# A change to a kernel

A Trainium2 kernel in raw Bass. Each change is traced through the code before it is run; then its result is given, and at the end why.

## The inputs

From the reference program:

~~~python
D_MODEL = 1024
BATCH = 1
SEQ = 512
DEPTH = 1
D_CONV = 1024
CONV_K = 31
D_RNN = 1280
LRU_HEADS = 16
LRU_BLOCK = D_RNN // LRU_HEADS
LRU_CONV_K = 4
LRU_C = 8.0
D_FF = ((int(math.ceil(8 * D_MODEL / 3)) + 255) // 256) * 256
IN_SPLITS = (2 * D_CONV, D_RNN, D_RNN, D_MODEL, D_MODEL)
D_IN = sum(IN_SPLITS)
EPS = 1e-6
D_FF_2 = 2816
N_MOD = 9
GLA_HEADS = 4
GLA_DK = D_MODEL // 2
GLA_DV = D_MODEL
GLA_HK = GLA_DK // GLA_HEADS
GLA_HV = GLA_DV // GLA_HEADS
GLA_RANK = 16
GLA_TAU = 16.0
GLA_CHUNK = 64
FOX_HEADS = 16
FOX_HD = D_MODEL // FOX_HEADS
FOX_W = FOX_HEADS * FOX_HD
Q_BLOCK = 128
SPLITS = (GLA_DK, GLA_DK, GLA_DV, GLA_RANK, GLA_DV, FOX_W, FOX_W, FOX_W, FOX_HEADS, D_MODEL, D_MODEL)
IN_COLS = 2 * GLA_DK + 2 * GLA_DV + GLA_RANK + 3 * FOX_W + FOX_HEADS + 2 * D_MODEL
_drawn_inputs = setup_inputs
def setup_inputs(seed=0):
    out = dict(first_inputs(seed))
    for name, value in second_inputs(seed + 1).items():
        if name != "x":
            out[name + "_2"] = value
    return out
def setup_inputs(seed=0):
    import zlib
    import numpy as np
    out = dict(_drawn_inputs(seed))
    spreads = {}
    factors = {'norm1_g': 4.742,
     'b_in': 2.683,
     'conv_dw_b': 10.443,
     'conv_ln_g': 28.54,
     'conv_ln_b': 29.64,
     'conv_b_out': 20.989,
     'lru_conv_b': 3.307,
     'lru_ba': 29.467,
     'lru_bx': 25.29,
     'norm2_g': 11.569,
     'norm_f_g': 2.668,
     'g_post_2': 3.064,
     'b_a_2': 4.912,
     'b_f_2': 52.408,
     'g_gla_2': 64.879,
     'w_pb_2': 4.3}
    for name, (base, spread) in spreads.items():
        noise = np.random.default_rng([zlib.crc32(name.encode()), seed]).standard_normal(out[name].shape)
        drawn = base * np.exp(spread * noise) if base else spread * noise
        out[name] = __import__('jax').numpy.asarray(drawn.astype(out[name].dtype))
    for name, factor in factors.items():
        out[name] = (out[name] * factor).astype(out[name].dtype)
    return out
~~~

## The kernel

This version passes the check below. Parts that the changes do not touch are left out, as marked.

~~~python
from contextlib import ExitStack
import concourse.bass as bass
from concourse import mybir
F32 = mybir.dt.float32
F32R = mybir.dt.float32r
I32 = mybir.dt.int32
U8 = mybir.dt.uint8
ACT = mybir.ActivationFunctionType
ALU = mybir.AluOpType
AX_X = mybir.AxisListType.X
ds = bass.ds
P = 128
T = 512
D = 1024
KD = D // P
# ... lines 16 to 20 left out
FA, FB = 12, 10
# ... lines 22 to 24 left out
FOX_HEADS, FOX_HD = 16, 64
# ... lines 26 to 33 left out
def make_plan():
    ffn = lambda n: [(f"gu{n}a", 4 * FA, 2 * FA), (f"dn{n}a", k_panels(FA, KD), KD),
# ... lines 36 to 65 left out
FILL_A = {n: 8 * i for i, n in enumerate(["h1", "u2", "hf1", "hf2", "hmix2", "ob", "hf3"])}
FILL_B = {}
# ... lines 68 to 70 left out
    FILL_B[_n] = _b
    _b += _c
NORM = {n: i for i, n in enumerate(["n1", "ln", "n2", "nf", "post1", "post2", "post3"])}
# ... lines 74 to 84 left out
def build(nc, stream, ada, xT, cols_d, consts_d, masks_d, wa2_d, out, spill_ga, spill_gb, spill_rv):
    ctx = ExitStack()
    with ctx:
        def sb(name, shape, dt=F32):
            return ctx.enter_context(nc.sbuf_tensor(name, shape, dt))
        def sem(name):
            return ctx.enter_context(nc.semaphore(name))
# ... lines 92 to 94 left out
        a_hi = sb("a_hi", [P, KD, T], F32R)
        a_lo = sb("a_lo", [P, KD, T], F32R)
        b_hi = sb("b_hi", [P, FA, T], F32R)
        b_lo = sb("b_lo", [P, FA, T], F32R)
# ... lines 99 to 104 left out
        sq = sb("sq", [P, 2, T])
        tmp = sb("tmp", [P, 2, T])
# ... lines 107 to 111 left out
        mods = sb("mods", [P, 72])
# ... lines 113 to 119 left out
        def col(name, k):
            at, n = COLS[name]
            return cols[:, at + k:at + k + 1] if isinstance(k, int) else cols[:, ds(k + at, 1)]
        def tiles(at, n):
            return G[:, at:at + n * T].rearrange("p (n t) -> p n t", t=T)
        X = tiles(X0, KD)
# ... lines 126 to 135 left out
        SIL = tiles(KD * T + 3 * D, 2)
# ... lines 137 to 147 left out
        RESET, LOW = sq[:, 0, :], sq[:, 1, :]
# ... lines 149 to 154 left out
        FHL, FLO = b_lo[:, 9, :], b_lo[32:48, 10, :]
        GA2, GB2 = tiles(12 * T, KD), tiles(B0, KD)
        QH = [tiles(8 * T, 4)[:, 0:2, :], tiles(B0 + 4 * T, 4)[:, 0:2, :]]
        KH = [tiles(8 * T, 4)[:, 2:4, :], tiles(B0 + 4 * T, 4)[:, 2:4, :]]
        ROWS, FROWS = [slice(0, 64), slice(64, 128)], [slice(64, 96), slice(32, 64)]
        def gb2(m):
            return GB2[:, (m + 4) % 8, :]
        def pa_out(m):
            return tiles(B0 + 8 * T, 3)[:, m, :] if m < 3 else tiles(8 * T, 4)[:, m - 3, :] if m < 7 else sq[:, 0, :]
# ... lines 164 to 169 stand in the diff
        pair = ctx.enter_context(nc.psum_tensor("bank6", [P, 2 * T], F32))
        bank += [pair[:, 0:T], pair[:, T:2 * T]]
        ADA_ACC = pair[:, :]
        AUX, BCAST = bank[4], bank[5]
        A5 = [G[:, S0 + j * T:S0 + (j + 1) * T] for j in (6, 7, 8)] + [XR[:, KR, LPAD:X_ST], a5[:, :]]
        IG = [AUX[:, :], BCAST[:, :], G[:, S0 + 5 * T:S0 + 6 * T], sq[:, 0, :], sq[:, 1, :]]
        SQUARED, SCANNED = bank[6][:, :], bank[7][:, :]
        def conv_banks(m):
            return (AUX[:, :], BCAST[:, :]) if m in (1, 3) else (bank[6][:, :], bank[7][:, :])
# ... lines 179 to 184 left out
        a_val, a_hi_w, opa = sem("a_val"), sem("a_hi_w"), sem("opa")
        b_val, b_hi_w, opb = sem("b_val"), sem("b_hi_w"), sem("opb")
        ld_x = [sem(f"ld_x_{i}") for i in range(4)]
        ld_c, ld_m, ld_w2, ld_ga, ld_x2 = (sem(f"ld_{n}") for n in ("c", "m", "w2", "ga", "x2"))
        ld_g2, ld_b2 = ([sem(f"ld_{n}2_{i}") for i in range(2)] for n in "gb")
        vchain = sem("vchain")
# ... lines 191 to 196 stand in the diff
        conv_added = sem("conv_added")
        mean_summed = sem("mean_summed")
        st_ready = sem("st_ready")
        bc_ready = sem("bc_ready")
        x_ready, scaled_y, root_out, x_pool = (sem(n) for n in ("x_ready", "scaled_y", "root_out", "x_pool"))
        x_odd, odd_scaled, even_scaled = (sem(n) for n in ("x_odd", "odd_scaled", "even_scaled"))
# ... lines 203 to 236 left out
            def next(self, ins):
                self.n += 1
                ins.then_inc(self.s, 1)
                self.eng.wait_ge(self.s, self.n if self.i is None else self.i * self.per + self.n)
# ... lines 241 to 252 left out
        def wait_used(eng, name, i, s):
            eng.wait_ge(used, i * per_turn(name)[0] + (PLAN[name][0] + s + 1 + SRING))
# ... lines 255 to 261 left out
        def wait_evac(eng, name, i, j):
            t = tile_no(name, j)
            eng.wait_ge(evac[t % 4], i * per_turn(name)[1] + (t // 4 + 2))
        def bank_of(name, j):
            return bank[tile_no(name, j) % 4]
        def evac_of(name, j):
            return evac[tile_no(name, j) % 4]
        block = ctx.enter_context(nc.Block())
        @block.sync
        def _(sp):
# ... lines 272 to 284 left out
            def ada_run(gu, mod0, turns):
                base = PLAN[gu][0] + 8
                with sp.Fori(0, turns) as i:
                    for s in range(8):
                        load(base, i, s)
                        if s == 0 and mod0 == 0:
                            sp.wait_ge(used, PLAN["mix"][0] + 2 + SRING)
# ... lines 292 to 304 left out
            for k in (0, 1, 2, 6, 3, 4, 7, 5):
# ... lines 306 to 309 left out
                sp.dma_start(out[:, k, :], X[:, k, :]).then_inc(out_done, 16)
            sp.wait_ge(out_done, 16 * KD)
        @block.gpsimd
        def _(pool):
            def low(i, s):
                pool.wait_ge(hi_done, i * 8 + (s + 1))
                pool.tensor_tensor(wlo[:, s % SRING, :], raw[:, s % RING, :], whi[:, s % SRING, :].bitcast(F32),
                                   ALU.subtract).then_inc(lo_done, 1)
# ... lines 318 to 325 left out
            def add_up(norm, k):
                pool.wait_ge(sq_ready, 8 * norm + k + 1)
                if k == 1:
                    pool.tensor_tensor(SQ_ACC, sq[:, 0, :], sq[:, 1, :], ALU.add).then_inc(sq_summed, 2)
                else:
                    pool.wait_ge(sq_summed, 8 * norm + k)
                    pool.tensor_tensor(SQ_ACC, SQ_ACC, sq[:, k % 2, :], ALU.add).then_inc(sq_summed, 1)
            pool.wait_ge(const_ready, 1)
            def add_odd(b, k):
                pool.wait_ge(odd_scaled, 4 * b + k // 2 + 1)
                pool.tensor_tensor(X[:, k, :], X[:, k, :], CROSS[:, k // 2 % 2, :], ALU.add).then_inc(x_odd, 1)
# ... lines 337 to 378 left out
            for j in range(2):
                pool.wait_ge(scaled_y, j + 1)
                pool.wait_ge(root_out, 1)
                pool.tensor_tensor(GSQ[:, j, :], GSQ[:, j, :], sq[:, 0, :], ALU.mult).then_inc(x_pool, 1)
                pool.wait_ge(x_pool, 2 * j + 1)
                pool.tensor_tensor(X[:, KD - 2 + j, :], X[:, KD - 2 + j, :], GSQ[:, j, :], ALU.add).then_inc(x_pool, 1)
        @block.scalar
        def _(act):
            own = Steps(act, achain)
            def split(name, i, s):
# ... lines 389 to 394 left out
                act.activation(whi[:, p % SRING, :], raw[:, p % RING, :], ACT.Copy).then_inc(hi_done, 1)
            def tick(name, i, s, n=2):
                for x in range(s, s + n):
                    split(name, i, x + AHEAD)
            def square(norm, k, value):
                if 8 * norm + k - 1 > 0:
                    act.wait_ge(sq_summed, 8 * norm + k - 1)
                act.activation(sq[:, k % 2, :], value, ACT.Square).then_inc(sq_ready, 1)
            def first_square(k, value):
                act.activation(SQ_FIRST[:, k, :], value, ACT.Square).then_inc(sq_ready, 1)
            def weighted_square(b, m):
                if m > 2:
                    act.wait_ge(gsq_added, 7 * b + m - 2)
                act.activation(GSQ[:, m % 2, :] if m else bank[7][:, :], Y[:, m, :], ACT.Square, scale=derived[:, 3 + b, m:m + 1])\
                   .then_inc(gsq_ready, 1)
            def round_a(fill, val, shift=None, name=None):
                between = {0: (0,), 5: (1, 2), 6: (3, 4)} if name in ("qka", "gu3a") else {0: (0,), 5: (1,), 6: (2,), 7: (3,)}
                for k in range(KD):
                    for x in between.get(k, ()):
                        tick(name, 0, x, 1)
                    act.wait_ge(a_val, val + k + 1)
                    if shift is None:
                        act.activation(a_hi[:, k, :], tmp[:, k % 2, :], ACT.Copy).then_inc(a_hi_w, 1)
                    else:
                        value = tmp[:, k % 2, :] if name == "gu2a" else bank[4][:, :]
                        act.activation(a_hi[:, k, :], value, ACT.Identity, bias=shift(k)).then_inc(a_hi_w, 1)
            def packed_tick(name, m, K):
                lo, hi = -(-m * K // 4), -(-(m + 1) * K // 4)
                tick(name, 0, lo, hi - lo)
            def wide_tick(name, i, j, begun=0):
                tick(name, i, *((begun, 5 - begun) if j == 0 else (4 + j, 1)))
            def ffn_gates(name, turns, begun=0):
                if begun:
                    gates_turn(name, 0, begun)
                with act.Fori(1 if begun else 0, turns) as i:
                    gates_turn(name, i)
# ... lines 431 to 436 stand in the diff
                       .then_inc(evac_of(name, 2 * pr), 1)
                    wide_tick(name, i, 2 * pr + 1)
                    wait_evac(act, name, i, 2 * pr + 1)
                    act.activation(b_hi[:, ds(i * 2 + pr, 1), :].rearrange("p a t -> p (a t)"), tmp[:, pr, :],
                                   ACT.Copy).then_inc(b_hi_w, 1)
            def ffn_down(name, K, norm, copy):
                for m in range(KD):
                    packed_tick(name, m, K)
                    if copy:
                        wait_used(act, name, 0, ((m + 1) * K - 1) // 4)
                        act.activation(Y[:, m, :], bank_of(name, m)[:, :], ACT.Copy).then_inc(evac_of(name, m), 1)
                    if norm is not None:
                        wait_evac(act, name, 0, m)
                        square(norm, m, (X if norm in (NORM["n2"], NORM["nf"]) else Y)[:, m, :])
                    if norm == NORM["post1"]:
                        weighted_square(0, m)
            def ffn(n, norm):
# ... lines 454 to 457 left out
            for j in range(4):
                act.dma_start(X[:, 2 * j:2 * j + 2, :], xT[:, 2 * j:2 * j + 2, :]).then_inc(ld_x[j], 16)
# ... lines 460 to 469 left out
            act.activation(lru_t[:, 1, :], lru_t[:, 0, :], ACT.Exp, scale=-1.0).then_inc(lam_e, 1)
            act.activation(small[:, 7, 0:8], cols[:, COLS["c_2"][0]:COLS["c_2"][0] + 8], ACT.Silu).then_inc(silc, 1)
# ... lines 472 to 474 left out
            def begin_taps(m):
# ... lines 476 to 481 left out
                act.activation(odd, U[:, m + 1, 1:1 + T], ACT.Copy, scale=col("conv_dw_w", 8 + m)).then_inc(first_taps, 1)
            for i in range(4):
                for pr in range(2):
# ... lines 485 to 488 left out
                    wait_used(act, "win", i, 5 + 2 * pr)
                    wait_evac(act, "win", i, 2 * pr - 4)
                    act.activation(R5[:, pr, :], bank[2 * pr + 1][:, :], ACT.Sigmoid,
                                   bias=col("b_in", 4 * i + 2 * pr + 1)).then_inc(evac[2 * pr + 1], 1)
# ... lines 493 to 501 left out
            def lru_gates(half):
                name = f"gates{half}"
                for o in range(10):
# ... lines 505 to 508 left out
                    if o == 1 and not half:
                        act.wait_ge(opb, FILL_B["xb"] + KR)
# ... lines 511 to 514 left out
                    act.activation(IG[m] if w else R5[:, m, :], bank_of(name, o)[:, :], ACT.Sigmoid,
                                   bias=col("lru_bx" if w else "lru_ba", n)).then_inc(evac_of(name, o), 1)
            def lru_decay(half, some):
                for m in some:
                    n = 5 * half + m
                    wait_evac(act, f"gates{half}", 0, 2 * m)
                    act.activation(A5[m], R5[:, m, :], ACT.Exp, scale=lru_c[:, 0, n:n + 1]).then_inc(achain, 1)
                    own.n += 1
                    act.wait_ge(achain, own.n)
                    act.activation(R5[:, m, :], R5[:, m, :], ACT.Tanh, scale=lru_c[:, 1, n:n + 1]).then_inc(decay, 1)
# ... lines 525 to 528 left out
            def first_gate(i, j):
# ... lines 530 to 535 left out
                act.activation(STG[m % 2], bank_of("ga", j)[:, :], ACT.Sigmoid, bias=col("b_in", 36 + m))\
                   .then_inc(evac_of("ga", j), 1)
                wait_evac(act, "ga", i, j)
                act.dma_start(spill_ga[:, m, :], STG[m % 2]).then_inc(stage_out[m % 2], 16)
            def second_gate(i, j):
# ... lines 541 to 543 left out
                act.activation(GB[:, m, :], bank_of("gb", j)[:, :], ACT.Sigmoid, bias=col("b_in", 44 + m))\
                   .then_inc(evac_of("gb", j), 1)
# ... lines 546 to 579 left out
            for j in range(4):
                second_gate(1, j)
                if j < 3:
                    tick("gb", 1, 5 + j, 1)
            for s in range(k_panels(KR, KD)):
                tick("lruo", 0, s, 1)
                if s == 1:
                    for j in range(2):
                        act.wait_ge(stage_out[j], 16 * KD // 2)
                    act.wait_ge(opb, FILL_B["yb"] + KR)
                    act.dma_start(GA[:, :, :], spill_ga).then_inc(ld_ga, 16)
                    act.dma_start(X[:, :, :], xT).then_inc(ld_x2, 16)
                if 6 <= s < 10:
                    for k in (2 * s - 12, 2 * s - 11):
                        act.wait_ge(centred, k + 1)
                        square(NORM["ln"], k, U[:, k, PAD:U_ST])
                for k in {11: (0,), 12: (1,), 13: (2, 3), 14: (4,), 15: (5,), 16: (6, 7)}.get(s, ()):
                    act.wait_ge(a_val, 8 + k + 1)
                    act.activation(tmp[:, k % 2, :], tmp[:, k % 2, :], ACT.Silu, bias=col("conv_ln_b", k)).then_inc(u_silu, 1)
            for m in range(KD + 1):
                if m < KD:
                    tick("convo", 0, 2 * m)
                if m:
                    act.wait_ge(b_val, m)
                    act.activation(b_hi[:, m - 1, :], tmp[:, (m - 1) % 2, :], ACT.Copy).then_inc(b_hi_w, 1)
# ... lines 605 to 612 stand in the diff
            round_a("hmix2", 32, lambda k: mods[:, 24 + k:25 + k], "qka")
            for t in range(8):
                wide_tick("qka", t // 4, t % 4, 5 if t == 0 else 0)
                wait_used(act, "qka", t // 4, 4 + t % 4)
                act.activation(QK[:, t % 4 * 2 + t // 4, :], bank_of("qka", t)[:, :], ACT.Copy,
                               scale=float(P) ** -0.5 if t < 4 else 1.0).then_inc(evac_of("qka", t), 1)
            act.dma_start(wa2, wa2_d).then_inc(ld_w2, 16)
            tick("low", 0, 0)
            wait_used(act, "low", 0, 1)
            act.activation(LOW[0:16, :], AUX[0:16, :], ACT.Copy).then_inc(low_out, 1)
            act.activation(LOW[32:48, :], AUX[32:48, :], ACT.Identity, bias=cols[32:48, COLS["b_f_2"][0]:NCOLS])\
               .then_inc(low_out, 1)
            def softplus_step(func, scale, bias):
                for h in range(5):
                    rows = slice(0, P) if h < 4 else slice(32, 48)
                    src = LT[rows, h, :] if func != ACT.Abs else (LA[rows, h, :] if h < 4 else LOW[rows, :])
                    if func == ACT.Ln:
                        act.activation(LT[rows, h, :], src, func, scale=scale, bias=bias).then_inc(la_ln, 1)
                    else:
                        own.next(act.activation(LT[rows, h, :], src, func, scale=scale))
            for i in range(2):
                for s in range(8):
                    tick("va", i, s, 1)
                    if i == 0 and s < GLA_HEADS:
                        act.wait_ge(la_psum, s + 1)
                        act.activation(LA[:, s, :], bank[4 + s][:, :], ACT.Identity, bias=col("b_a_2", s)).then_inc(la_z, 1)
# ... lines 639 to 647 left out
                for t in range(4):
                    act.activation(VA[:, t, i * SOME:(i + 1) * SOME], bank_of("va", t)[:, :], ACT.Copy)\
                       .then_inc(evac_of("va", t), 1)
# ... lines 651 to 654 left out
            def first_exps(i):
                act.wait_ge(gla_first, i * len(GLA_FIRST) + 1)
                act.activation(EB, BC, ACT.Exp, scale=1 / TAU).then_inc(gla_exp_first, 1)
                act.wait_ge(gla_first, i * len(GLA_FIRST) + 3)
                m = P >> 1
                for half, scale in ((slice(0, m), -1 / TAU), (slice(m, 2 * m), 1 / TAU)):
                    v = E2[1].rearrange("p (n m) -> p n m", m=2 * m)[:, :, half]
                    act.activation(v, v, ACT.Exp, scale=scale).then_inc(gla_exp_first, 1)
            first_exps(0)
            with act.Fori(0, GLA_HEADS) as i:
# ... lines 665 to 669 left out
                def keep_rows(t):
                    wait_used(act, "rv", i, 7 if t < 4 else 2 * t + 1)
                    act.wait_ge(rows_out[t % 2], i * 64 + 16 * (t // 2 + 1))
                    act.activation(tmp[:, t % 2, :], bank_of("rv", t)[:, :], ACT.Copy).then_inc(evac_of("rv", t), 1)
# ... lines 674 to 677 left out
                for label in GLA_EXP:
# ... lines 679 to 695 left out
                    else:
# ... lines 697 to 700 left out
                        else:
                            wait_in("y")
                            ins = act.activation(ONH[:, ds(i, 1), arg, :].rearrange("p a e -> p (a e)"), out_ps, ACT.Copy,
                                                 scale=small[:, 6, arg:arg + 1])
# ... lines 705 to 721 left out
            def keep_qk(j):
                wait_used(act, "qkb", 0, 2 * j + 1)
                to = (KH if j % 2 else QH)[j // 2 % 2]
                for e in range(2):
                    ins = act.activation(to[ROWS[e], e, :], bank_of("qkb", j)[ROWS[e], :], ACT.Copy,
                                         scale=1.0 if j % 2 else FOX_HD ** -0.5)
                ins.then_inc(evac_of("qkb", j), 1)
# ... lines 729 to 735 left out
            for j in range(2):
# ... lines 737 to 740 left out
                for t in range(4):
                    v = R2[:, t, j * SOME:(j + 1) * SOME]
                    act.activation(v, v, ACT.Silu).then_inc(r_silu, 1)
# ... lines 744 to 746 left out
            for m in range(KD):
# ... lines 748 to 752 left out
                act.activation(b_hi[:, m, :], bank[4 + m % 2][:, :], ACT.Copy, scale=col("g_gla_2", m)).then_inc(b_hi_w, 1)
# ... lines 754 to 757 left out
            def operand_hi(m):
                wait_evac(act, "heads", 0, m)
                act.activation(a_hi[:, m, :], OB[:, m, :], ACT.Copy).then_inc(a_hi_w, 1)
            for s in range(STEPS):
                n = (s % 4 + 1) * P
                for u in (2 * s, 2 * s + 1):
# ... lines 764 to 766 left out
                    act.activation(PT[:, u % 2, 0:n], bank[4 + u % 2][:, 0:n], ACT.Copy).then_inc(fox_pt, 1)
# ... lines 768 to 791 left out
            for m in range(KD + 1):
                if m < KD:
                    tick("pb", 0, 2 * m)
# ... lines 795 to 799 left out
                if m:
                    act.wait_ge(b_val, KD + m)
                    act.activation(b_hi[:, m - 1, :], tmp[:, (m - 1) % 2, :], ACT.Copy).then_inc(b_hi_w, 1)
            for m in range(KD):
                tick("wout", 0, 2 * m)
                wait_used(act, "wout", 0, 2 * m + 1)
                act.activation(Y[:, m, :], bank_of("wout", m)[:, :], ACT.Copy).then_inc(evac_of("wout", m), 1)
                wait_evac(act, "wout", 0, m)
                square(NORM["post2"], m, Y[:, m, :])
                weighted_square(1, m)
            round_a("hf3", 40, lambda k: mods[:, 48 + k:49 + k], "gu3a")
            ffn(3, NORM["post3"])
            for j in range(2):
                act.activation(GSQ[:, j, :], Y[:, KD - 2 + j, :], ACT.Copy, scale=derived[:, 5, KD - 2 + j:KD - 1 + j])\
                   .then_inc(scaled_y, 1)
            act.wait_ge(bc_ready, 12)
            act.activation(sq[:, 0, :], bank[6][:, :], ACT.Copy).then_inc(root_out, 1)
        @block.tensor
        def _(pe):
            def panel(name, i, s, ks, out_ps, ops, first, last, q0=0, done=True, ready=None):
                p = PLAN[name][0] + s
# ... lines 821 to 830 left out
                if done:
# ... lines 832 to 835 left out
            OPA, OPB = (a_hi, a_lo), (b_hi, b_lo)
            def tile8(name, i, j, ops, ready, fill, wait_ops):
                bank_free(name, i, j)
                for h in range(2):
                    if wait_ops:
                        pe.wait_ge(ready, fill + 4 * h + 4)
                    panel(name, i, 2 * j + h, range(4 * h, 4 * h + 4), bank_of(name, j)[:, :], ops, h == 0, h == 1)
            def stage8(name, ops, ready, fill, turns):
                with pe.Fori(0, turns) as i:
                    for j in range(4):
                        tile8(name, i, j, ops, ready, fill, j == 0)
            def wide_turn(name, i, ops, ready, fill, halves=(0, 1), beside=None):
                for h in halves:
                    for j in range(4):
                        if h == 0:
                            bank_free(name, i, j)
                        panel(name, i, 4 * h + j, range(4 * h, 4 * h + 4), bank_of(name, j)[:, :], ops, h == 0, h == 1,
                              ready=(ready, fill) if j == 0 else None)
                        if beside:
                            beside(4 * h + j)
            def first_turn(name, ops, ready, fill, beside=None, late=False):
                for k in range(4 if late else 2):
                    for j in range(4):
                        if k == 0:
# ... lines 860 to 865 stand in the diff
                              ready=(ready, fill))
                    for k in (6, 7):
                        for j in range(4):
                            panel(name, 0, 4 + j, (k,), bank_of(name, j)[:, :], ops, False, k == KD - 1, q0=k - 4,
                                  done=k == KD - 1, ready=(ready, fill) if j == 0 else None)
                    return
# ... lines 872 to 877 stand in the diff
                    first_turn(name, ops, ready, fill, late=late)
                with pe.Fori(max(later, 1), turns) as i:
                    wide_turn(name, i, ops, ready, fill)
            def tile_packed(name, m, K, ops, ready, fill, beside=None):
                bank_free(name, 0, m)
                k = 0
                while k < K:
                    f = m * K + k
                    n = min(4 - f % 4, K - k)
                    if m == 0:
                        pe.wait_ge(ready, fill + k + n)
                    panel(name, 0, f // 4, range(k, k + n), bank_of(name, m)[:, :], ops, k == 0, k + n == K,
                          q0=f % 4, done=(f + n) % 4 == 0)
                    if beside and (f + n) % 4 == 0:
                        beside(f // 4)
                    k += n
            def sum_tile(k, value, done):
# ... lines 895 to 897 left out
                if done is not None:
                    mm.then_inc(done, 1)
            def sum_up(norm):
                pe.wait_ge(sq_summed, 8 * norm + KD - 1)
                sum_tile(0, SQ_ACC, None)
                sum_square(norm, KD - 1)
# ... lines 904 to 911 left out
            def sums_between(b, norm):
# ... lines 913 to 915 left out
                sum_at(AUX, 0, sq[:, (KD - 1) % 2, :]).then_inc(sq_summed, 1)
# ... lines 917 to 932 left out
            def sum_both(k):
                pe.wait_ge(sq_ready, 8 * NORM["nf"] + k + 1)
# ... lines 935 to 938 left out
            def keep_warm(n, where=7):
                for _ in range(n):
                    pe.matmul(bank[where][:, 0:P], ones[:, :], ones[:, :], start=True, stop=True)
            def broadcast(n, src=small[:, 1, 0:4], dst=BCAST, warm=0):
                keep_warm(warm)
                pe.wait_ge(st_ready, n)
                for j in range(4):
                    mm = pe.matmul(dst[:, j * P:(j + 1) * P], src[:, j:j + 1].to_broadcast([P, P]), ident,
                                   start=j == 0, stop=j == 3, skip_group_check=True)
                mm.then_inc(bc_ready, 1)
            def ffn(n, norm, ada_mods, fill):
                for half, K in (("a", FA), ("b", FB)):
# ... lines 951 to 953 left out
                    if with_ada:
                        m0 = 0 if half == "a" else 6
                        def ada_sum(turns_done):
                            pe.wait_ge(ada_used, turns_done * 8 + (8 * m0 + ADA_SLOTS))
                            for j in range(8):
                                mm = pe.matmul(AUX[:, 8 + j:9 + j], ADA_SUM[:, j * P:(j + 1) * P], ones[:, 0:1],
# ... lines 960 to 966 stand in the diff
                            wide_turn(name, i, OPA, opa, fill, beside=lambda n: ada_sum(i) if n == 2 else None)
                        ada_sum(with_ada)
                    if turns > with_ada:
                        first = 0 if half == "a" and not with_ada else 1
                        if not first:
                            first_turn(name, OPA, opa, fill, late=n == 3)
                        with pe.Fori(max(with_ada, 1 - first), turns) as i:
                            wide_turn(name, i, OPA, opa, fill)
                    name = f"dn{n}{half}"
                    for m in range(KD):
                        tile_packed(name, m, K, OPB, opb, FILL_B[f"ffn{n}{half}"])
# ... lines 978 to 983 left out
                else:
                    sum_up(norm)
            pe.wait_ge(const_ready, 1)
            keep_warm(14)
# ... lines 988 to 991 left out
            def lru_gates(half):
                name = f"gates{half}"
                for o in range(10):
# ... lines 995 to 997 left out
                    pe.wait_ge(opb, FILL_B["xb"] + 5 * half + ks[-1] + 1)
# ... lines 999 to 1001 left out
            for i in range(2):
                wide_turn("ga", i, OPA, opa, FILL_A["h1"])
            lru_gates(1)
            for i in range(2):
                wide_turn("gb", i, OPA, opa, FILL_A["h1"])
            def statistics(p):
# ... lines 1008 to 1012 left out
                if p == 4:
                    pe.wait_ge(ix_done, KR)
                    broadcast(2)
                if 6 <= p < 10:
                    for k in (2 * p - 12, 2 * p - 11):
                        sum_square(NORM["ln"], k)
                if p == 10:
                    broadcast(3)
            for m in range(KD):
                tile_packed("lruo", m, KR, OPB, opb, FILL_B["yb"], statistics)
            for m in range(KD):
# ... lines 1024 to 1032 stand in the diff
            keep_warm(6)
            ffn(2, NORM["post1"], False, FILL_A["hf2"])
            two_roots(7)
            def row_panel(name, i, k, ops):
                hi, lo = ops
                p = PLAN[name][0] + k
                pe.wait_ge(lo_done, i * per_turn(name)[0] + (p + 1 + RING))
                for j in range(4):
# ... lines 1041 to 1043 left out
                    out_ps = bank_of(name, j)[:, :]
# ... lines 1045 to 1049 left out
            fill = FILL_A["hmix2"]
            wide_stage("qka", OPA, opa, fill, 2, late=True)
            for h in range(2):
                panel("low", 0, h, range(4 * h, 4 * h + 4), AUX[:, :], OPA, h == 0, h == 1)
            row_panel("va", 0, 0, OPA)
# ... lines 1055 to 1063 left out
            with pe.Fori(0, GLA_HEADS) as i:
                def wait_in(what):
                    pe.wait_ge(gla_in, i * len(GLA_IN) + (GLA_IN.index(what) + 2))
                def beside(l):
# ... lines 1068 to 1124 left out
            def qk_half(q):
# ... lines 1126 to 1128 left out
                panel("qkb", 0, q // 2, (k, k + 1), bank_of("qkb", j)[:, :], OPA, k == 0, k == 6, q0=k % 4,
                      done=q % 2 == 1)
# ... lines 1131 to 1140 left out
            for m in range(KD):
                if m % 4 == 0:
                    pe.wait_ge(r_prod, m + 4)
                if m >= 2:
                    pe.wait_ge(opb, FILL_B["oa"] + m - 1)
# ... lines 1146 to 1155 left out
            def turned(u):
                if u < 2:
                    pe.wait_ge(opb, FILL_B["oa"] + KD - 1 + u)
# ... lines 1159 to 1164 left out
            for s in range(STEPS):
# ... lines 1166 to 1173 left out
                else:
                    if s == STEPS - 8:
                        pe.wait_ge(opb, FILL_B["oa"] + KD)
# ... lines 1177 to 1196 left out
        def _(dve):
            own = Steps(dve, vchain)
            stat = [0]
            filled = {"a": 0, "b": 0}
# ... lines 1201 to 1226 left out
            def lo_a(fill, k, shift=None, at=None):
                dve.wait_ge(a_hi_w, FILL_A[fill] + k + 1)
                if shift is None:
                    ins = dve.tensor_tensor(a_lo[:, k, :], tmp[:, k % 2, :], a_hi[:, k, :].bitcast(F32), ALU.subtract)
                else:
                    ins = dve.scalar_tensor_tensor(out=a_lo[:, k, :], in0=tmp[:, k % 2, :] if at is None else at, scalar=shift(k),
                                                   in1=a_hi[:, k, :].bitcast(F32), op0=ALU.add, op1=ALU.subtract)
                ins.then_inc(opa, 1)
            def operand_a(fill, scale, shift=None):
                for k in range(KD + 1):
                    if k < KD:
                        if k > 1:
                            dve.wait_ge(opa, FILL_A[fill] + k - 1)
                        dve.scalar_tensor_tensor(out=tmp[:, k % 2, :], in0=X[:, k, :], scalar=scale(k), in1=BCAST[:, :],
                                                 op0=ALU.mult, op1=ALU.mult).then_inc(a_val, 1)
                    if k:
                        lo_a(fill, k - 1, shift)
                filled["a"] = FILL_A[fill] + KD
            def ada_block(i, mod0, s):
                slot = s % ADA_SLOTS
                dve.wait_ge(ada_landed[slot], i * (16 * 8 // ADA_SLOTS) + (16 * 8 // ADA_SLOTS * mod0 + 16 * (s // ADA_SLOTS + 1)))
                c = small[:, 7, s:s + 1]
                if s == 0:
                    ins = dve.tensor_scalar(ADA_ACC, ADA[:, slot, :], c, None, ALU.mult)
                else:
                    ins = dve.scalar_tensor_tensor(out=ADA_SUM if s == 7 else ADA_ACC, in0=ADA[:, slot, :], scalar=c,
# ... lines 1253 to 1259 stand in the diff
                dve.tensor_tensor(tmp[:, pr, :], SIL[:, pr, :], bank_of(name, 2 * pr + 1)[:, :], ALU.mult)\
                   .then_inc(evac_of(name, 2 * pr + 1), 1)
                dve.wait_ge(b_hi_w, i * 2 + (at + pr + 1))
                dve.tensor_tensor(b_lo[:, ds(i * 2 + pr, 1), :].rearrange("p a t -> p (a t)"), tmp[:, pr, :],
                                  b_hi[:, ds(i * 2 + pr, 1), :].rearrange("p a t -> p (a t)").bitcast(F32),
                                  ALU.subtract).then_inc(opb, 1)
            def derive():
                for b in range(3):
                    own.next(dve.scalar_tensor_tensor(
                        out=derived[:, b, :], in0=mods[:, 24 * b + 8:24 * b + 16], scalar=1.0,
                        in1=cols[:, COLS["g_pre_2"][0] + 8 * b:COLS["g_pre_2"][0] + 8 * b + 8], op0=ALU.add, op1=ALU.mult))
                    own.next(dve.scalar_tensor_tensor(
                        out=derived[:, 3 + b, :], in0=mods[:, 24 * b + 16:24 * b + 24], scalar=1.0 if b == 1 else 0.5,
# ... lines 1273 to 1275 left out
            def cross(b, name, m):
                wait_evac(dve, name, 0, m)
                own.next(dve.scalar_tensor_tensor(out=CROSS[:, m % 2, :] if m else bank[6][:, :], in0=Y[:, m, :],
                                                  scalar=derived[:, 3 + b, m:m + 1], in1=X[:, m, :], op0=ALU.mult,
# ... lines 1280 to 1291 left out
            def ffn(n, with_ada):
                for half, K in (("a", FA), ("b", FB)):
# ... lines 1294 to 1326 left out
                    for m in range(KD):
# ... lines 1328 to 1333 left out
                        dve.tensor_tensor(acc[:, m, :], acc[:, m, :], bank_of(name, m)[:, :], ALU.add)\
                           .then_inc(evac_of(name, m), 1)
# ... lines 1336 to 1380 left out
            def conv_taps(m, lo, hi):
                dst = U[:, m, PAD:U_ST]
                even, odd = conv_banks(m)
                for k in range(lo, hi):
# ... lines 1385 to 1398 left out
                    if k == TAPS - 1:
                        own.all()
                        dve.tensor_tensor(dst, even, tmp[:, 0, :], ALU.add).then_inc(conv_done, 1)
# ... lines 1402 to 1415 left out
            def lru_conv(m):
# ... lines 1417 to 1427 left out
                dve.tensor_copy(b_hi[:, m, :], dst).then_inc(b_hi_w, 1)
                dve.wait_ge(b_hi_w, m + 1)
                dve.tensor_tensor(b_lo[:, m, :], dst, b_hi[:, m, :].bitcast(F32), ALU.subtract).then_inc(opb, 1)
# ... lines 1431 to 1444 left out
            def lru_scan(half):
                for m in range(5):
# ... lines 1447 to 1451 left out
                    if n:
                        dve.wait_ge(opb, FILL_B["yb"] + n)
# ... lines 1454 to 1456 left out
                    dve.tensor_copy(b_hi[:, n, :], SCANNED).then_inc(b_hi_w, 1)
                    dve.wait_ge(b_hi_w, KR + n + 1)
                    dve.tensor_tensor(b_lo[:, n, :], SCANNED, b_hi[:, n, :].bitcast(F32), ALU.subtract).then_inc(opb, 1)
                dve.wait_ge(opb, FILL_B["yb"] + 5 * half + 5)
# ... lines 1461 to 1472 left out
            def gate_recurrent(m):
                wait_used(dve, "lruo", 0, ((m + 1) * KR - 1) // 4)
                wait_evac(dve, "gb", m // 4, m % 4)
                dve.tensor_tensor(GB[:, m, :], bank_of("lruo", m)[:, :], GB[:, m, :], ALU.mult)\
                   .then_inc(evac_of("lruo", m), 1)
# ... lines 1478 to 1482 left out
            for k in range(KD):
                dve.tensor_tensor(U[:, k, PAD:U_ST], U[:, k, PAD:U_ST], BCAST[:, :], ALU.subtract).then_inc(centred, 1)
            gate_recurrent(1)
            norm_stat(NORM["ln"])
            for k in range(KD + 1):
                if k < KD:
                    if k > 1:
                        dve.wait_ge(opa, FILL_A["u2"] + k - 1)
                    dve.scalar_tensor_tensor(out=tmp[:, k % 2, :], in0=U[:, k, PAD:U_ST], scalar=col("conv_ln_g", k),
                                             in1=BCAST[:, :], op0=ALU.mult, op1=ALU.mult).then_inc(a_val, 1)
                if k:
                    dve.wait_ge(u_silu, k)
                    dve.tensor_copy(a_hi[:, k - 1, :], tmp[:, (k - 1) % 2, :]).then_inc(a_hi_w, 1)
# ... lines 1496 to 1498 left out
            filled["a"] = FILL_A["u2"] + KD
# ... lines 1500 to 1503 left out
            for m in range(KD + 1):
                if m < KD:
                    if m > 1:
                        dve.wait_ge(opb, FILL_B["mix"] + m - 1)
                    wait_used(dve, "convo", 0, 2 * m + 1)
                    dve.scalar_tensor_tensor(out=tmp[:, m % 2, :], in0=bank_of("convo", m)[:, :], scalar=col("conv_b_out", m),
                                             in1=GA[:, m, :], op0=ALU.add, op1=ALU.mult).then_inc(evac_of("convo", m), 1)
                    wait_evac(dve, "convo", 0, m)
                    wait_evac(dve, "lruo", 0, m)
                    dve.tensor_tensor(tmp[:, m % 2, :], tmp[:, m % 2, :], GB[:, m, :], ALU.add).then_inc(b_val, 1)
                if m:
                    dve.wait_ge(b_hi_w, FILL_B["mix"] + m)
                    dve.tensor_tensor(b_lo[:, m - 1, :], tmp[:, (m - 1) % 2, :], b_hi[:, m - 1, :].bitcast(F32),
# ... lines 1517 to 1528 stand in the diff
            r1, sum2, r12 = (small[:, r, 0:4] for r in (4, 6, 5))
            rsqrt(sums[:, :, 0], 4, 1.0 / D)
            own.next(dve.tensor_copy(r1, small[:, 1, 0:4]))
            own.next(dve.tensor_tensor(sum2, sums[:, :, 1], r1, ALU.mult))
            own.next(dve.tensor_tensor(sum2, sum2, r1, ALU.mult))
            own.next(dve.tensor_copy(X_SUM, sum2))
# ... lines 1535 to 1538 left out
            operand_a("hf2", lambda k: derived[:, 6, k:k + 1], lambda k: mods[:, k:k + 1])
            dve.wait_ge(bc_ready, stat[0])
            for k in range(KD):
                dve.scalar_tensor_tensor(out=X[:, k, :], in0=X[:, k, :], scalar=col("norm_f_g", k), in1=bank[6][:, :],
                                         op0=ALU.mult, op1=ALU.mult).then_inc(x_ready, 1)
            dve.wait_ge(x_ready, KD)
            def residual(b):
                for k in range(KD - 1):
                    t = (bank[0], bank[1], bank[2], bank[3], bank[7], AUX)[k % 6]
                    if k < KD - 2:
                        ins = dve.scalar_tensor_tensor(out=t[:, :], in0=Y[:, k, :], scalar=derived[:, 3 + b, k:k + 1],
                                                       in1=BCAST[:, :], op0=ALU.mult, op1=ALU.mult)
# ... lines 1551 to 1557 left out
                    if k:
                        t = (bank[0], bank[1], bank[2], bank[3], bank[7], AUX)[k - 1]
                        dve.tensor_tensor(X[:, k - 1, :], X[:, k - 1, :], t[:, :], ALU.add).then_inc(x_ready, 1)
# ... lines 1561 to 1574 left out
            def next_block(b, fill):
# ... lines 1576 to 1581 left out
                def added(k):
                    dve.wait_ge(even_scaled, 4 * b + k // 2 + 1)
                    dve.tensor_tensor(X[:, k, :], X[:, k, :], bank[7][:, :], ALU.add).then_inc(x_ready, 1)
                def value(k):
# ... lines 1586 to 1589 left out
                    if k:
                        dve.wait_ge(opa, FILL_A[fill] + k)
# ... lines 1592 to 1636 left out
            dve.tensor_tensor(FLO, f_log, FHL[32:48, :].bitcast(F32), ALU.subtract).then_inc(f_split, 1)
# ... lines 1638 to 1752 left out
            def keep_heads(p):
                dve.wait_ge(fox_o, 4 * p + 4)
                dve.tensor_copy(OB[:, p, :], bank_of("heads", p)[:, :]).then_inc(evac_of("heads", p), 1)
            def operand_lo(m):
                dve.wait_ge(a_hi_w, FILL_A["ob"] + m + 1)
                dve.tensor_tensor(a_lo[:, m, :], OB[:, m, :], a_hi[:, m, :].bitcast(F32), ALU.subtract).then_inc(opa, 1)
            def keep_pa(m):
                wait_used(dve, "pa", 0, 2 * m + 1)
                dve.tensor_copy(pa_out(m), bank_of("pa", m)[:, :]).then_inc(evac_of("pa", m), 1)
# ... lines 1762 to 1772 left out
            for m in range(KD):
                dve.wait_ge(b_hi_w, FILL_B["oa"] + m + 1)
                dve.scalar_tensor_tensor(out=b_lo[:, m, :], in0=bank[4 + m % 2][:, :], scalar=col("g_gla_2", m),
                                         in1=b_hi[:, m, :].bitcast(F32), op0=ALU.mult, op1=ALU.subtract).then_inc(opb, 1)
# ... lines 1777 to 1804 left out
            for m in range(KD + 1):
                if m < KD:
# ... lines 1807 to 1810 left out
                    dve.wait_ge(opb, FILL_B["merged"] + m - 1)
                    dve.tensor_tensor(tmp[:, m % 2, :], bank_of("pb", m)[:, :], gb2(m), ALU.mult)\
                       .then_inc(evac_of("pb", m), 1)
                    wait_evac(dve, "pb", 0, m)
                    dve.tensor_tensor(tmp[:, m % 2, :], tmp[:, m % 2, :], GA2[:, m, :], ALU.add).then_inc(b_val, 1)
                if m:
                    dve.wait_ge(b_hi_w, FILL_B["merged"] + m)
                    dve.tensor_tensor(b_lo[:, m - 1, :], tmp[:, (m - 1) % 2, :], b_hi[:, m - 1, :].bitcast(F32),
                                      ALU.subtract).then_inc(opb, 1)
# ... lines 1820 to 1879 left out
    at = np.cumsum([0, 512, 512, 1024, 16, 1024, 1024, 1024, 1024, 16, 1024, 1024])
# ... lines 1881 to 1926 left out
~~~

## The check

Each version is built for the chip and then run in the instruction-level simulator with its race detector on. The run must end, and the outputs must be finite and agree with the reference within bounds. A version can fail by a data race, a semaphore race, a deadlock, NaN or inf, wrong values, a read of memory that it has not written, or a refusal by the build. The simulator fills memory that was never written with NaN and refuses most reads of bytes that still belong to an earlier tile.

## Change 1, to the kernel above

~~~diff
--- before.py
+++ after.py
@@ -164,6 +164,7 @@
         assert B0 + 11 * T <= G_END and 20 * T <= X0
         SQ_FIRST = tiles(S0, KD)
         SQ_ACC = tmp[:, 1, :]
+        ROOT_ROW = sq[:, 1, :]
         CA, BA, CROSS, GSQ = G[:, 8 * T:9 * T], G[:, 9 * T:10 * T], tiles(10 * T, 2), tiles(12 * T, 2)
         X_SUM, ROOT1, ROOT2, SUM_T = small[:, 5, 8:12], small[:, 4, 8:12], small[:, 4, 12:16], small[:, 6, 8:12]
         bank = [ctx.enter_context(nc.psum_tensor(f"bank{i}", [P, T], F32)) for i in range(6)]
@@ -191,6 +192,7 @@
         achain = sem("achain")
         const_ready = sem("const_ready")
         sq_ready = sem("sq_ready")
+        silued, gated = sem("silued"), sem("gated")
         sq_summed = sem("sq_summed")
         pair_ready = sem("pair_ready")
         gsq_ready, gsq_added, cross_ready, between = (sem(n) for n in ("gsq_ready", "gsq_added", "cross_ready", "between"))
@@ -431,6 +433,15 @@
             def gates_turn(name, i, begun=0):
                 for pr in range(2):
                     wide_tick(name, i, 2 * pr, begun)
+                    if name in ("gu1a", "gu1b"):
+                        done = i * 2 + (FILL_B["ffn" + name[2:]] - FILL_B["ffn1a"] + pr + 1)
+                        wait_evac(act, name, i, 2 * pr)
+                        act.activation(SIL[:, pr, :], SIL[:, pr, :], ACT.Silu).then_inc(silued, 1)
+                        wide_tick(name, i, 2 * pr + 1)
+                        act.wait_ge(gated, done)
+                        act.activation(b_hi[:, ds(i * 2 + pr, 1), :].rearrange("p a t -> p (a t)"), tmp[:, pr, :],
+                                       ACT.Copy).then_inc(b_hi_w, 1)
+                        continue
                     wait_used(act, name, i, 4 + 2 * pr)
                     wait_evac(act, name, i, 2 * pr + 1 - 4)
                     act.activation(SIL[:, pr, :], bank_of(name, 2 * pr)[:, :], ACT.Silu)\
@@ -605,8 +616,9 @@
             for m in range(KD):
                 tick("mix", 0, 2 * m)
                 wait_evac(act, "mix", 0, m)
+                act.activation(a_hi[:, m, :], X[:, m, :], ACT.Copy, scale=col("norm2_g", m)).then_inc(a_hi_w, 1)
                 square(NORM["n2"], m, X[:, m, :])
-            round_a("hf1", 16, name="gu1a")
+            tick("gu1a", 0, 0, 4)
             ffn(1, NORM["nf"])
             round_a("hf2", 24, lambda k: mods[:, k:k + 1], "gu2a")
             ffn(2, NORM["post1"])
@@ -860,6 +872,8 @@
                             bank_free(name, 0, j)
                         panel(name, 0, j, (k,), bank_of(name, j)[:, :], ops, k == 0, False, q0=k, done=k == 3,
                               ready=(ready, fill) if j == 0 else None)
+                    if beside and k == 1:
+                        beside[0]()
                 if late:
                     for k, j in ((4, 0), (4, 1), (5, 0), (5, 1), (4, 2), (4, 3), (5, 2), (5, 3)):
                         panel(name, 0, 4 + j, (k,), bank_of(name, j)[:, :], ops, False, False, q0=k - 4, done=False,
@@ -872,6 +886,8 @@
                 for j in range(4):
                     panel(name, 0, j, (2, 3), bank_of(name, j)[:, :], ops, False, False, q0=2,
                           ready=(ready, fill) if j == 0 else None)
+                if beside:
+                    beside[1]()
                 wide_turn(name, 0, ops, ready, fill, (1,))
             def wide_stage(name, ops, ready, fill, turns, later=0, late=False):
                 if not later:
@@ -960,7 +976,7 @@
                                                start=(j == 0), stop=(j == 7), skip_group_check=True)
                             mm.then_inc(ada_psum, 1)
                         if half == "a":
-                            first_turn(name, OPA, opa, fill)
+                            first_turn(name, OPA, opa, fill, (lambda: sum_up(NORM["n2"]), lambda: broadcast(4)))
                         else:
                             wide_turn(name, 0, OPA, opa, fill)
                         with pe.Fori(1, with_ada) as i:
@@ -1024,9 +1040,6 @@
                 tile8("convo", 0, m, OPA, opa, FILL_A["u2"], m == 0)
             for m in range(KD):
                 tile8("mix", 0, m, OPB, opb, FILL_B["mix"], m == 0)
-            sum_up(NORM["n2"])
-            broadcast(4, warm=5)
-            keep_warm(10)
             ffn(1, NORM["nf"], True, FILL_A["hf1"])
             broadcast(5, src=small[:, 5, 0:4], warm=12)
             broadcast(6, src=small[:, 4, 0:4], dst=bank[6])
@@ -1253,7 +1266,26 @@
                                                    in1=ADA_ACC, op0=ALU.mult, op1=ALU.add)
                 ins.then_inc(ada_used, 1)
                 dve.wait_ge(ada_used, i * 8 + (8 * mod0 + s + 1 + ADA_SLOTS))
+            def scaled_pair(name, i, pr, at):
+                done = i * 2 + (at - FILL_B["ffn1a"] + pr + 1)
+                wait_used(dve, name, i, 4 + 2 * pr)
+                dve.tensor_tensor(SIL[:, pr, :], bank_of(name, 2 * pr)[:, :], ROOT_ROW, ALU.mult)\
+                   .then_inc(evac_of(name, 2 * pr), 1)
+                wait_used(dve, name, i, 5 + 2 * pr)
+                dve.wait_ge(opb, i * 2 + (at + pr - 1))
+                dve.tensor_tensor(tmp[:, pr, :], bank_of(name, 2 * pr + 1)[:, :], ROOT_ROW, ALU.mult)\
+                   .then_inc(evac_of(name, 2 * pr + 1), 1)
+                dve.wait_ge(silued, done)
+                wait_evac(dve, name, i, 2 * pr + 1)
+                dve.tensor_tensor(tmp[:, pr, :], SIL[:, pr, :], tmp[:, pr, :], ALU.mult).then_inc(gated, 1)
+                dve.wait_ge(b_hi_w, i * 2 + (at + pr + 1))
+                dve.tensor_tensor(b_lo[:, ds(i * 2 + pr, 1), :].rearrange("p a t -> p (a t)"), tmp[:, pr, :],
+                                  b_hi[:, ds(i * 2 + pr, 1), :].rearrange("p a t -> p (a t)").bitcast(F32),
+                                  ALU.subtract).then_inc(opb, 1)
             def gate_pair(name, i, pr, at):
+                if name in ("gu1a", "gu1b"):
+                    scaled_pair(name, i, pr, at)
+                    return
                 wait_evac(dve, name, i, 2 * pr)
                 wait_used(dve, name, i, 5 + 2 * pr)
                 dve.wait_ge(opb, i * 2 + (at + pr - 1))
@@ -1517,12 +1549,21 @@
                                       ALU.subtract).then_inc(opb, 1)
             filled["b"] = FILL_B["mix"] + KD
             dve.wait_ge(ld_x2, 16)
+            def unscaled_lo(k):
+                dve.wait_ge(a_hi_w, FILL_A["hf1"] + k + 1)
+                wait_evac(dve, "mix", 0, k)
+                dve.scalar_tensor_tensor(out=a_lo[:, k, :], in0=X[:, k, :], scalar=col("norm2_g", k),
+                                         in1=a_hi[:, k, :].bitcast(F32), op0=ALU.mult, op1=ALU.subtract).then_inc(opa, 1)
             for m in range(KD):
                 wait_used(dve, "mix", 0, 2 * m + 1)
                 dve.tensor_tensor(X[:, m, :], X[:, m, :], bank_of("mix", m)[:, :], ALU.add)\
                    .then_inc(evac_of("mix", m), 1)
+                if m:
+                    unscaled_lo(m - 1)
+            unscaled_lo(KD - 1)
+            filled["a"] = FILL_A["hf1"] + KD
             norm_stat(NORM["n2"])
-            operand_a("hf1", lambda k: col("norm2_g", k))
+            own.next(dve.tensor_copy(ROOT_ROW, BCAST[:, :]))
             ffn(1, True)
             dve.wait_ge(sq_summed, 8 * (NORM["nf"] + 1))
             sums = AUX[:, 0:8].rearrange("p (j w) -> p j w", w=2)
~~~

### Trace

1. Hunks in order.
   - `ROOT_ROW = sq[:, 1, :]` is a new name for half of `sq`.
   - New semaphores `silued` and `gated`.
   - ACT `gates_turn`: for gu1a/gu1b, Silu in place on `SIL`, then `b_hi` from `tmp` after `gated`.
   - ACT mix loop: writes `a_hi[:, m, :]` from `X`, increments `a_hi_w`. `round_a("hf1", 16, name="gu1a")` becomes `tick("gu1a", 0, 0, 4)`.
   - PE `first_turn`: two hooks. The ffn call passes `sum_up` and `broadcast(4)`, and the standalone calls and warm matmuls go (AUX, BCAST, bank 7).
   - DVE `scaled_pair`: `SIL`, `tmp`, `b_lo`; `evac`, `silued`, `gated`, `opb`.
   - DVE mix loop: `unscaled_lo` writes `a_lo`, increments `opa`. `operand_a("hf1", ...)` goes, and a copy BCAST to `ROOT_ROW` comes in.

2. Can the early `a_hi[:, 0, :]` write overtake convo matmuls reading `a_hi`? ACT first runs `wait_evac(act, "mix", 0, m)`. DVE raises that evac after `wait_used(dve, "mix", 0, 2 * m + 1)`. The mix matmuls come after all of convo on PE, and the Trainium skill's TensorE page says MATMULs start and complete in program order. `unscaled_lo(k)` stands behind the same evac and behind `a_hi_w`. That wait closes it for m = 0, and so for 1 to 7.

3. `X` as read by `unscaled_lo`: DVE wrote it itself, so a completion wait is needed. `wait_evac(dve, "mix", 0, k)` is that wait. Counts: `a_hi_w` stands at 16 after u2. ACT raises it to 17 at m = 0 and to 24 at m = 7. `unscaled_lo` waits 16 + k + 1, which matches. `opa` also goes 16 to 24, and `filled["a"]` becomes 24.

4. Does the mix loop block itself? At m = 3, DVE adds X[3] and then waits `a_hi_w` 19 for k = 2. ACT wrote that after evac 2. Before it, ACT passes `square` for k = 1, needing `sq_summed` 16, which Pool or the earlier norm supplies. The chain has no need of DVE's step 4. `SQ_ACC` in `tmp[:, 1, :]` is no longer shared with an `operand_a` during this time.

5. PE hooks. After k = 0 and 1 of gu1a on banks 0 to 3, `sum_up` waits `sq_summed` 23. ACT has issued all eight squares before `tick("gu1a", 0, 0, 4)`, so a tick waiting on `used` of a gu1a panel cannot hold them up. Then panels (2, 3) run, and `broadcast(4)` waits `st_ready` 4 from `norm_stat`, which follows all `unscaled_lo` calls. PE needs `opa` up to 20 for those panels, and DVE has raised 24. BCAST is bank 5, separate from the open groups in banks 0 to 3, so their written-bits survive. No cycle here.

6. `ROOT_ROW`: `square` at k = 7 writes `sq[:, 1, :]` and PE sums it. `norm_stat` depends on that sum, so the copy comes after the last read. `own.next` waits for the copy before `ffn(1, True)`. The next writer of that half is `square(NORM["nf"], 1, ...)`, behind `wait_evac` of the second down projection, which DVE raises after its gate reads. The lines naming `ADA_SUM` are left out, so its place cannot be checked. The verdict does not use it.

7. `scaled_pair` counts. For gu1a, i = 0, pr = 0: `done` = 1. DVE writes `SIL[0]` and raises evac; ACT waits that evac, applies Silu, `silued` = 1. DVE writes `tmp[0]`, waits `silued` 1 and its own evac, multiplies, `gated` = 1. ACT waits `gated` 1, writes `b_hi`, and DVE waits `b_hi_w` at + 1. Middle trip i = 3, pr = 1: `done` = 8 and exactly eight products exist. Last of half a: i = 5, pr = 1, `done` = 12 = FA. Half b starts from the FILL_B difference, 12, and continues with 13.

8. Reuse of `tmp[pr]` next turn: `dve.wait_ge(opb, i * 2 + (at + pr - 1))` covers the previous `b_lo` read, and the preceding `b_hi_w` wait covers ACT's read. Reuse of `SIL[pr]`: the product that read it raised `gated`, which ACT awaited before the `b_hi_w` that DVE awaited. Panels: ACT ticks 4 + 2pr before waiting for DVE's evac, so DVE's `wait_used(..., 4 + 2 * pr)` has its weights split. Operands: one PSUM input plus one SBUF input, legal for VectorE.

9. What went away with `operand_a("hf1", ...)`? It carried eight increments of `a_val`:
   `dve.scalar_tensor_tensor(out=tmp[:, k % 2, :], ...).then_inc(a_val, 1)`.
   `round_a("hf1", 16, ...)` held their waits, 17 to 24. The new operand writes raise `a_hi_w` and `opa`; `scaled_pair` raises `evac`, `gated` and `opb`. Does anything printed make up `a_val`? No added line increments it.

10. Follow `a_val`. The u2 fill waits `act.wait_ge(a_val, 8 + k + 1)` and DVE increments once per k, so it ends at 16. The old hf1 took it to 24, agreeing with the constant in `round_a("hf2", 24, ...)`, which is unchanged. Unseen lines between are not altered by the diff. In the old version they left a base of 24, since a larger base would have let ACT read `tmp` early. The base is now 16.

11. Run hf2. DVE `operand_a("hf2", ...)`: k = 0 writes `tmp[0]`, `a_val` = 17. k = 1: the `opa` wait is skipped since k > 1 is false, it writes `tmp[1]`, `a_val` = 18, then `lo_a("hf2", 0, shift)` runs `dve.wait_ge(a_hi_w, FILL_A[fill] + k + 1)`, needing 25. `a_hi_w` is 24 after hf1. ACT in `round_a` at k = 0 runs `act.wait_ge(a_val, val + k + 1)`, needing 25, and sees 18. ACT would raise `a_hi_w` only after it. Each waits on the other for good. Even all eight DVE increments would give 24, still short of 25.

12. Does something else fail earlier? Steps 2 to 8 found ordered accesses up to the end of ffn 1. PE, at gu2a, waits on `opa` above 24 and stops as well. The stall holds on every schedule.

13. Weighing: the missing eight `a_val` increments stop ACT and DVE at the first piece of hf2, with no dependence on timing. The new ROOT_ROW and gate exchange hold in the printed code. The forecast is a hang at the start of the second feed-forward's operand.

Verdict before the run: it deadlocks (chance of passing: 3 in 100).

### Result

The version deadlocked.

~~~text
DeadlockException: Deadlock detected!
simulate(): machine quiescent with 29 timeline(s) still parked — deadlock:
  core 0 I-1351: parked on SemWait { wait: SyncWait { sync_type: semaphore, id: 108, ant_name: Some("hi_done"), wait_mode: sem_ge_reg, wait_value: None, wait_reg: Some("Pool_tmp_1348") }, receive_overhead_ns: 35 }
  core 0 I-14800: parked on SemWait { wait: SyncWait { sync_type: semaphore, id: 116, ant_name: Some("a_hi_w"), wait_mode: sem_ge_imm, wait_value: Some(25), wait_reg: None }, receive_overhead_ns: 7 }
[cut]
~~~

## Trying a fix

Steps 9 to 11 found it: I-14800 is parked on `a_hi_w` at 25, the first `lo_a` of hf2; the message is cut before ACT's wait. Every later `a_val` base must drop by eight: hf2, and likewise `round_a` for hmix2 and hf3.

~~~diff
--- before.py
+++ after.py
@@ -621,7 +621,7 @@
             tick("gu1a", 0, 0, 4)
             ffn(1, NORM["nf"])
-            round_a("hf2", 24, lambda k: mods[:, k:k + 1], "gu2a")
+            round_a("hf2", 16, lambda k: mods[:, k:k + 1], "gu2a")
             ffn(2, NORM["post1"])
-            round_a("hmix2", 32, lambda k: mods[:, 24 + k:25 + k], "qka")
+            round_a("hmix2", 24, lambda k: mods[:, 24 + k:25 + k], "qka")
             for t in range(8):
                 wide_tick("qka", t // 4, t % 4, 5 if t == 0 else 0)
@@ -820,5 +820,5 @@
                 square(NORM["post2"], m, Y[:, m, :])
                 weighted_square(1, m)
-            round_a("hf3", 40, lambda k: mods[:, 48 + k:49 + k], "gu3a")
+            round_a("hf3", 32, lambda k: mods[:, 48 + k:49 + k], "gu3a")
             ffn(3, NORM["post3"])
             for j in range(2):
~~~

ACT now waits for 17 to 24 in hf2, 25 to 32 in hmix2 and 33 to 40 in hf3, matching one increment per piece. `a_hi_w` and `opa` keep their totals. The parked wait shows that DVE got past feed-forward 1, which supports the new gates. What remains is a left-out wait on `a_val` with its own constant, a reuse of `sq[:, 1, :]` inside left-out lines, or a value error that the hang hid. These look less likely. Chance of passing: 87 in 100.

The patched version passed the check.

The run confirms that the three lowered bases let the kernel end with values within bounds, with the new gates and PE hooks in place; it was not run on a chip. The patch cures the fault: it adds no order and gives up no part of the change. The hf2 base answers the printed hang. The hmix2 and hf3 bases were never run apart from it, so that each of them had to drop rests on the count of eight increments per fill. The VectorE lines that raise `a_val` for those two fills are among the lines left out, so the printed code does not show that count; the passing run agrees with it.

## Why change 1 failed

The rule that decides the case comes from the code: `a_val` is a running count, and `round_a` waits for its absolute value `val + k + 1`. Before the change, the eight increments of `operand_a("hf1", ...)` kept that count level with the base 24. With the lowered bases, each copy waits for exactly the VectorE write that it reads.

A chip would hang on the failing version too: the semaphore cannot be satisfied there either, and the Trainium skill's debugging page names an unsatisfiable set of semaphore waits as a usual cause of hangs (not run).

The trace in hindsight. The forecast of a hang at the start of the second feed-forward's operand was right, and for the real cause. Steps 9 to 11 decide the case and hold. Step 6 says that the lines naming `ADA_SUM` are left out, which is too broad: two lines that use it are printed, and what is missing is the line that gives its place, so the place does stay open. Step 7's half-b start relies on `FILL_B` lines that are left out. The patched version keeps the gate exchange, `ROOT_ROW` and the PE hooks, so the simulator accepts those orders with the bases corrected. The failing run stopped before hmix2 and hf3, so it did not exercise their stale bases of 32 and 40.

To carry over. When a change removes a stage that raised a running semaphore, recount every later absolute wait on that semaphore, including waits with constant bases in lines the change does not touch. Do this for each semaphore of the removed stage separately, since here `a_hi_w` and `opa` were made up and `a_val` was not.
